# A change to a kernel

A Trainium2 kernel in raw Bass. Each change is traced through the code before it is run; then its result is given, and at the end why.

## The inputs

From the reference program:

~~~python
D_MODEL = 1024
BATCH = 1
SEQ = 512
DEPTH = 1
N_HEADS_A = D_MODEL // 128
HEAD_DIM_A = 64
A_QK_WIDTH = N_HEADS_A * 2 * HEAD_DIM_A
A_V_WIDTH = N_HEADS_A * 2 * HEAD_DIM_A
N_HEADS_B = D_MODEL // 128
DK_B = 128
DV_B = 128
B_QK_WIDTH = N_HEADS_B * DK_B
B_V_WIDTH = N_HEADS_B * DV_B
CONV_B = 4
CHUNK_B = 64
N_BRANCH = 2
D_FF = ((8 * D_MODEL // 3 + 127) // 128) * 128
CONV_FF = 3
D_PLE = 256
N_BUCKETS = 32
MAX_DISTANCE = 128
Q_BLOCK = 128
EPS = 1e-6
NEG_INF = -1e30
SPLITS = (A_QK_WIDTH, A_QK_WIDTH, A_V_WIDTH, B_QK_WIDTH, B_QK_WIDTH, B_V_WIDTH, B_V_WIDTH, N_HEADS_B, N_HEADS_B, N_BRANCH * D_MODEL)
D_IN = sum(SPLITS)
kernel_name = "hybrid_diffattn_gdn_convffn_block"
_drawn_inputs = setup_inputs
def setup_inputs(seed: int = 0) -> dict:
    key = jax.random.key(seed)
    ks = jax.random.split(key, 26)
    f32 = jnp.float32
    nrm = lambda k, shape, s: jax.random.normal(k, shape, f32) * s
    gain = lambda k, shape: 1.0 + 0.02 * jax.random.normal(k, shape, f32)
    dt = jnp.exp(jax.random.uniform(ks[10], (DEPTH, N_HEADS_B), f32, math.log(1e-3), math.log(1e-1)))
    return {
        "x": nrm(ks[0], (BATCH, SEQ, D_MODEL), 1.0),
        "p": nrm(ks[1], (DEPTH, BATCH, SEQ, D_PLE), 1.0),
        "w_in": nrm(ks[2], (DEPTH, D_MODEL, D_IN), D_MODEL ** -0.5),
        "attn_norm": gain(ks[3], (DEPTH, D_MODEL)),
        "qnorm_a": gain(ks[4], (DEPTH, HEAD_DIM_A)),
        "knorm_a": gain(ks[5], (DEPTH, HEAD_DIM_A)),
        "lam_a": nrm(ks[6], (DEPTH, 4, HEAD_DIM_A), 0.1),
        "subln_a": gain(ks[7], (DEPTH, 2 * HEAD_DIM_A)),
        "rel_bias": nrm(ks[8], (N_BUCKETS, N_HEADS_A), 0.3),
        "conv_b": nrm(ks[9], (DEPTH, CONV_B, 2 * B_QK_WIDTH + B_V_WIDTH), CONV_B ** -0.5),
        "a_log_b": jnp.log(jax.random.uniform(ks[11], (DEPTH, N_HEADS_B), f32, 1.0, 16.0)),
        "dt_bias_b": dt + jnp.log(-jnp.expm1(-dt)),
        "onorm_b": gain(ks[12], (DEPTH, DV_B)),
        "w_br_a": nrm(ks[13], (DEPTH, A_V_WIDTH, D_MODEL), A_V_WIDTH ** -0.5),
        "w_br_b": nrm(ks[14], (DEPTH, B_V_WIDTH, D_MODEL), B_V_WIDTH ** -0.5),
        "w_out": nrm(ks[15], (DEPTH, D_MODEL, D_MODEL), D_MODEL ** -0.5),
        "ffn_norm": gain(ks[16], (DEPTH, D_MODEL)),
        "w_up": nrm(ks[17], (DEPTH, D_MODEL, 2 * D_FF), D_MODEL ** -0.5),
        "conv_ff": nrm(ks[18], (DEPTH, CONV_FF, 2 * D_FF), CONV_FF ** -0.5),
        "conv_ff_bias": nrm(ks[19], (DEPTH, 2 * D_FF), 0.01),
        "w_down": nrm(ks[20], (DEPTH, D_FF, D_MODEL), D_FF ** -0.5),
        "ple_norm": gain(ks[21], (DEPTH, D_MODEL)),
        "w_ple_gate": nrm(ks[22], (DEPTH, D_MODEL, D_MODEL), D_MODEL ** -0.5),
        "w_ple_proj": nrm(ks[23], (DEPTH, D_PLE, D_MODEL), D_PLE ** -0.5),
    }
def setup_inputs(seed=0):
    import zlib
    import numpy as np
    out = dict(_drawn_inputs(seed))
    spreads = {}
    factors = {'attn_norm': 3.555,
     'qnorm_a': 7.974,
     'knorm_a': 6.906,
     'subln_a': 52.531,
     'onorm_b': 42.52,
     'ffn_norm': 12.279,
     'conv_ff_bias': 24.311,
     'ple_norm': 200.0,
     'rel_bias': 4.738,
     'p': 8.0,
     'w_ple_gate': 8.0,
     'w_ple_proj': 8.0}
    for name, (base, spread) in spreads.items():
        noise = np.random.default_rng([zlib.crc32(name.encode()), seed]).standard_normal(out[name].shape)
        drawn = base * np.exp(spread * noise) if base else spread * noise
        out[name] = __import__('jax').numpy.asarray(drawn.astype(out[name].dtype))
    for name, factor in factors.items():
        out[name] = (out[name] * factor).astype(out[name].dtype)
    return out
~~~

## The kernel

This version passes the check below. Parts that the changes do not touch are left out, as marked.

~~~python
import math
from contextlib import ExitStack
import numpy as np
import concourse.bass as bass
from concourse import mybir
F32 = mybir.dt.float32
F32R = mybir.dt.float32r
ALU = mybir.AluOpType
ACT = mybir.ActivationFunctionType
AX_X = mybir.AxisListType.X
P = 128
T = 512
NT = T // P
D = 1024
KD = D // P
H = 8
HEAD = 64
SUB = 32
# ... lines 19 to 25 stand in the diff
PLE = 256
KP = PLE // P
PIECE = 2
EPS = 1e-6
NEG = -1e30
LAM_INIT = 0.8 - 0.6 * math.exp(0.0)
COLS = {"qa": 0, "ka": D, "va": 2 * D, "qb": 3 * D, "kb": 4 * D, "vb": 5 * D, "zb": 6 * D,
        "ba": 7 * D, "g0": 7 * D + 16, "g1": 8 * D + 16}
C_ID, C_CUM, C_HALF, C_ONES, C_MASK = range(5)
C_PICK = 5 * P
C_HOT = C_PICK + 16
LINE = 384
CONST_COLS = C_HOT + LINE
PA_ATTN, PA_FFN, PA_PLE, PA_CONV, PA_QN, PA_KN, PA_SUB, PA_ON = 0, 8, 16, 24, 120, 121, 122, 123
PA_TAP = (128, 128 + 44, 256)
PA_FBIAS = 256 + 44
def constants():
    c = np.zeros((P, CONST_COLS), np.float32)
    j, i = np.meshgrid(np.arange(P), np.arange(P), indexing="ij")
    def put(n, a):
        c[:, n * P:(n + 1) * P] = a
    put(C_ID, j == i)
    put(C_CUM, j <= i)
    put(C_HALF, j // HEAD == i // HEAD)
    put(C_ONES, np.ones((P, P)))
    put(C_MASK, np.where(j <= i, 0.0, NEG))
    r = 255 - np.arange(LINE)[::-1]
    n = np.maximum(r, 0)
    big = 16 + (np.log(np.maximum(n, 1) / 16) / math.log(128 / 16) * 16).astype(np.int64)
    bucket = np.where(n < 16, n, np.minimum(big, 31))
    hot = np.zeros((33, LINE), np.float32)
    hot[np.where(r >= 0, bucket, 32), np.arange(LINE)] = 1.0
    hot[31] -= 1.0
    c[0:33, C_HOT:] = hot
    c[:, C_PICK:C_HOT] = np.arange(P)[:, None] % 16 == np.arange(16)[None, :]
    return c
class Chunk:
    def __init__(self, number, slot, arrival, bank, uses):
        self.number = number
        self.slot = slot
        self.arrival = arrival
        self.bank = bank
        self.uses = uses
class Segment:
    def __init__(self, stream, turns, slots, banks):
        self.first, self.turns, self.slots, self.banks = stream.count, turns, slots, banks
        self.slot0, self.bank0 = dict(stream.slot), dict(stream.bank)
        stream.count += turns * len(slots)
        for s in slots:
            stream.slot[s] = stream.slot.get(s, 0) + turns
        for b in banks:
            stream.bank[b] = stream.bank.get(b, 0) + turns
    def at(self, n, turn=0):
        turn, n = turn + n // len(self.slots), n % len(self.slots)
        s, b = self.slots[n], self.banks[n]
        return Chunk(turn * len(self.slots) + (self.first + n), s,
                     turn * self.slots.count(s) + (self.slot0.get(s, 0) + self.slots[:n].count(s) + 1),
                     b, turn * self.banks.count(b) + (self.bank0.get(b, 0) + self.banks[:n].count(b)))
FIRST = ("qa", "ka", "va")
TURN = ("qb", "vb", "qa", "ka", "va", "zb")
LATE = ("qb", "vb", "zb")
KEY_BANKS = (5, 6, 7)
HEAD_BANKS = (1, 0, 2)
AHEAD = {"qa": 2, "ka": 2, "va": 2, "qb": 1, "vb": 1, "zb": 1}
class Stream:
    def __init__(self):
        self.count, self.slot, self.bank = 0, {}, {3: 1}
        self.ba = Segment(self, 1, [0], [0])
        def heads(n):
            k = self.count - 1
            return Segment(self, 1, [(self.count + i) % 4 for i in range(n)], [HEAD_BANKS[(k + i) % 3] for i in range(n)])
        self.keys = heads(H)
        self.first = heads(len(FIRST))
        self.lead = heads(len(TURN))
        self.heads = [heads(len(TURN)) for _ in range(H - 2)]
# ... lines 101 to 107 stand in the diff
        for name, n in FFN_ORDER:
            if name == "up":
                self.up[n] = Segment(self, FFN_PARTS[n] // 2, slots, four)
            else:
                self.down[n] = Segment(self, KD // 4, slots, four)
        self.ple = Segment(self, KD // 2, slots, four)
FFN_PARTS = (8, 8, 6)
FFN_FIRST = (0, 8, 16)
FFN_ORDER = (("up", 0), ("up", 1), ("down", 0), ("up", 2), ("down", 1), ("down", 2))
FFN_HALF = (0, 1, 0)
def build(nc, x, p, w_in, attn_norm, qnorm_a, knorm_a, lam_a, subln_a, rel_bias, conv_b, a_log_b,
          dt_bias_b, onorm_b, w_br_a, w_br_b, w_out, ffn_norm, w_up, conv_ff, conv_ff_bias, w_down,
          ple_norm, w_ple_gate, w_ple_proj, consts, out):
    stream = Stream()
    ctx = ExitStack()
    with ctx:
        def sb(name, shape, dt=F32, stack=ctx):
            return stack.enter_context(nc.sbuf_tensor(name, shape, dt))
        sems = {}
        def sem(name):
            if name not in sems:
                sems[name] = ctx.enter_context(nc.semaphore(name))
            return sems[name]
        raw = [sb(f"w_raw{s}", [P, KD, P]) for s in range(4)]
        whi = [sb(f"w_hi{s}", [P, KD, P], F32R) for s in range(4)]
        wlo = [sb(f"w_lo{s}", [P, KD, P], F32R) for s in range(4)]
        hn_hi = sb("hn_hi", [P, KD, T], F32R)
        hn_lo = sb("hn_lo", [P, KD, T], F32R)
        sq = sb("sq", [P, C_HOT])
        pt = sb("pt", [P, 3 * P])
        sums_r = sb("sums_r", [P, 2, P], F32R)
        sm = sb("sm", [P, 64])
        def const(n):
            return sq[:, n * P:(n + 1) * P]
        ident, cum, half, ones, mask = map(const, range(5))
        pick = sq[:, C_PICK:C_HOT]
        LOW, UP = slice(0, HEAD), slice(HEAD, P)
        def strip(b):
            return slice(SUB * b, SUB * (b + 1))
        room = ExitStack()
        mx_hi = sb("mx_hi", [P, KD, T], F32R, room)
        mx_lo = sb("mx_lo", [P, KD, T], F32R, room)
        room.close()
        room = ExitStack()
        u0, u1, s0, tn, vr0, vr1 = (sb(n, [P, T], F32, room) for n in ("u0", "u1", "s0", "tn", "vr0", "vr1"))
        p_tok = sb("p_tok", [P, NT, PLE], F32, room)
# ... lines 154 to 262 left out
        high_ready, low_ready, product_ready = sem("w_high"), sem("w_low"), sem("product")
# ... lines 264 to 281 left out
        def _(sp):
            def load(c, w, col0, k=KD, row0=0):
                if not isinstance(c.number, int):
                    split = sp.to_reg(c.number - 3)
                    sp.wait_ge(sem("consts_in"), 16)
                    sp.wait_ge(low_ready, split)
                elif c.number > 3:
                    sp.wait_ge(low_ready, c.number - 3)
# ... lines 290 to 340 left out
            for h in range(H - 2):
                for n, name in enumerate(TURN):
                    if n == 2:
                        rows_of(h + 1)
                    load(stream.heads[h].at(n), w_in0, h * P + (COLS[name] + AHEAD[name] * P))
# ... lines 346 to 349 left out
            for seg, gate, branch in ((stream.mix_a, COLS["g0"], bra0), (stream.mix_b, COLS["g1"], brb0)):
# ... lines 351 to 382 left out
            with sp.Fori(0, KD - 1) as n:
                sp.wait_ge(sem("y_ready"), n + 1)
                sp.dma_start(out[0, :, bass.ds(n * P, P)].rearrange("(t p) c -> p t c", p=P),
                             y_tok[:, :, bass.ds(n * P, P)]).then_inc(sem("stored"), 16)
            for half_ in range(2):
                ts = slice(2 * half_, 2 * half_ + 2)
                sp.wait_ge(sem("y_ready"), KD + half_)
                sp.dma_start(out[0, half_ * T // 2:(half_ + 1) * T // 2, (KD - 1) * P:D].rearrange("(t p) c -> p t c", p=P),
                             y_tok[:, ts, (KD - 1) * P:D]).then_inc(sem("stored"), 16)
            sp.wait_ge(sem("stored"), 16 * (KD + 1))
        @block.gpsimd
        def _(pool):
            def split(c, k=KD):
                pool.wait_ge(high_ready, c.number + 1)
                for k0 in range(0, k, PIECE):
                    ks = slice(k0, min(k0 + PIECE, k))
                    ins = pool.tensor_tensor(wlo[c.slot][:, ks, :], raw[c.slot][:, ks, :],
                                             whi[c.slot][:, ks, :].bitcast(F32), ALU.subtract)
                ins.then_inc(low_ready, 1)
            def both(c):
                if isinstance(c.number, int):
                    come, multiplied = c.arrival * 16, c.number - 3
                else:
                    come, multiplied = pool.to_reg(c.arrival * 16), pool.to_reg(c.number - 3)
                    pool.wait_ge(sem("consts_in"), 16)
                pool.wait_ge(arrived[c.slot], come)
                if not isinstance(multiplied, int) or multiplied > 0:
                    pool.wait_ge(product_ready, multiplied)
                pool.tensor_copy(whi[c.slot][:, :, :], raw[c.slot][:, :, :]).then_inc(high_ready, 1)
                split(c)
            pool.memset(o_a[:, 1:H + 1, :], 0.0).then_inc(sem("xf_set"), 1)
            pool.wait_ge(arrived[0], 16)
            pool.tensor_copy(whi[0][:, :, 0:16], raw[0][:, :, 0:16]).then_inc(high_ready, 1)
            pool.wait_ge(high_ready, 1)
            pool.tensor_tensor(whi[0][:, :, 16:32], raw[0][:, :, 0:16], whi[0][:, :, 0:16].bitcast(F32),
                               ALU.subtract).then_inc(low_ready, 1)
            for n in range(H):
                both(stream.keys.at(n))
            for c in [stream.first.at(n) for n in range(len(FIRST))] + [stream.lead.at(n) for n in range(len(TURN))]:
                both(c)
            def query_scale(h):
                pool.wait_ge(sem("a_r"), h * 2 + 1)
                pool.wait_ge(sem("a_scores"), h * 4 + 1)
                pool.tensor_tensor(qa[:, :], qa_raw[:, :], sqr[0][:, :], ALU.mult).then_inc(sem("q_scaled"), 1)
            for h in range(H - 2):
                for n in range(len(TURN)):
                    both(stream.heads[h].at(n))
                    if h > 0 and n == 1:
                        query_scale(h + 1)
                    if h == 0 and n == 0:
                        pool.wait_ge(sem("turned_back"), 2)
                        pool.wait_ge(low_ready, stream.heads[0].at(0).number + 1)
                        for b in range(2):
                            pool.tensor_copy(xf[strip(b), :, strip(b)], li[strip(b), :, :]).then_inc(sem("xf_set"), 1)
                            pool.wait_ge(sem("xf_set"), b + 2)
            for n in range(len(LATE)):
                both(stream.late.at(n))
                if n == 1:
                    query_scale(H - 1)
            for n in range(13):
                both(stream.mix_a.at(n))
            for n in range(13, 16):
                split(stream.mix_a.at(n))
            segments = [(stream.mix_b, [KD] * 4), (stream.out, [KD] * 4)]
            for name, part in FFN_ORDER:
                if name == "up":
                    segments.append((stream.up[part], [KD] * 4))
                else:
                    segments.append((stream.down[part], [FFN_PARTS[part]] * 4))
            segments.append((stream.ple, [KD, KP] * 2))
            for seg, ks in segments:
                with pool.Fori(0, seg.turns) as n:
                    for q in range(4):
                        split(seg.at(q, n), ks[q])
        @block.tensor
        def _(pe):
            for name in ("a_turned", "a_scores"):
                pe.sem_inc(sem(name), 1)
            def gemm(c, x_hi, x_lo, k=KD, x0=0, more=None, ready=None):
                pe.wait_ge(low_ready, c.number + 1)
                if not isinstance(c.uses, int) or c.uses > 0:
                    pe.wait_ge(bank_free[c.bank], c.uses)
                acc = bank[c.bank][:, :]
                for i in range(k):
                    if ready is not None:
                        pe.wait_ge(sem(ready[0]), ready[1] + i + 1)
                    for n, (w, xx) in enumerate(((whi, x_hi), (whi, x_lo), (wlo, x_hi))):
                        last = i == k - 1 and n == 2
                        mm = pe.matmul(acc, w[c.slot][:, i, :], xx[:, x0 + i, :],
                                       start=(i == 0 and n == 0), stop=last)
                    if i < k - 1:
                        yield
                if more is not None:
                    mm = more(acc)
                mm.then_inc(product_ready, 1)
                yield
            def run(*gens):
                for g in gens:
                    for _ in g:
                        pass
            class Fill:
                def __init__(self, *gens):
                    self.gens = list(gens)
                def step(self, n=1):
                    for _ in range(n):
                        while self.gens:
                            try:
                                next(self.gens[0])
                                break
                            except StopIteration:
                                self.gens.pop(0)
# ... lines 494 to 520 left out
            def gate_products(i):
                pe.wait_ge(low_ready, 1)
# ... lines 523 to 646 left out
            def pair_low(g):
                b = (5, 7)[g]
                pe.wait_ge(sem("turned_back"), 1)
                for n in range(HALF):
                    m = g * HALF + n
                    at = slice(n * SUB, (n + 1) * SUB)
                    pe.matmul(bank[b][strip(1), at], dd[strip(0), m, SUB:2 * SUB], dd[strip(0), m, 0:SUB],
                              start=True, stop=True)
                    mm = pe.matmul(bank[b][strip(3), at], dd[strip(2), m, SUB:2 * SUB], dd[strip(2), m, 0:SUB],
                                   start=True, stop=True)
                mm.then_inc(sem("inverse_u"), 1)
# ... lines 658 to 704 left out
            def lead_turn(at, fill):
                f = Fill(*fill)
                f.step(1)
                scores(0, 0)
                f.step(6)
                turn_w(0, 0)
                f.step(1)
                scores(0, 1)
                f.step(8)
                turn_w(0, 1)
                f.step(1)
                scores(0, 2)
                f.step(8)
                turn_w(0, 2)
                f.step(1)
                scores(0, 3)
                k_turn(0)
                f.step(8)
                qk_sum(1, 0, at("qa"))
                turn_w(0, 3)
                v_turn(0)
                f.step(2)
                attend(0)
                f.step(3)
                attention_sum(0)
                f.step(2)
                qk_sum(1, 1, at("ka"))
                f.rest()
            def turn(h, at, fill, attention=True, more_a=True, steps=STEPS):
                a = h + 1
                f = Fill(*fill)
                before, scan = steps
                if attention:
                    scores(a, 0)
                else:
                    pe.wait_ge(sem("oa_done"), H + 1)
                f.step(before[0])
                pe.wait_ge(sem("q_silu"), h + 1)
                if h > 0:
                    pe.wait_ge(sem("ob_scaled"), h)
                    pe.wait_ge(sem("ob_sq"), h)
                else:
                    pe.wait_ge(sem("k_copied"), 1)
                for t in range(NT):
                    s = slice(t * P, (t + 1) * P)
                    mm = pe.matmul(tiles(6)[:, t, :], key(h)[:, s], qb[:, s], start=True, stop=True)
# ... lines 751 to 763 stand in the diff
                if attention:
                    scores(a, 1)
                pe.wait_ge(sem("vb_ready"), h + 1)
                pe.wait_ge(sem("qk_read"), h + 1)
                for t in range(NT):
# ... lines 769 to 775 stand in the diff
                    f.step(3)
                else:
                    f.step(before[3])
                if attention:
                    turn_w(a, 1)
                f.step(before[4])
                if attention:
                    scores(a, 2)
                    k_turn(a)
                if h < 2:
                    half_low(h)
                elif h < H // 2:
                    halves(h)
                f.step(before[5])
                if attention:
                    turn_w(a, 2)
                if h == 0:
                    half_high(0)
                if h == 1:
                    halves(1)
                f.step(before[6])
                if attention:
                    scores(a, 3)
                f.step(before[7])
                if more_a:
                    qk_sum(h + 2, 0, at("qa"))
                pe.wait_ge(sem("xf_ready"), min(h + 1, H // 2))
                pe.wait_ge(sem("xf_set"), 3)
                pe.wait_ge(sem("turned_read"), h + 1)
                pe.matmul(tiles(7)[:, 0, :], xf[:, h * NT, :], vbt[:, 0, :], start=True, stop=True).then_inc(sem("v_mm"), 1)
                if attention:
                    turn_w(a, 3)
                    v_turn(a)
                for t in range(NT):
                    ts = slice(t * P, (t + 1) * P)
                    if t > 0:
                        pe.wait_ge(sem("state"), h * 3 + t)
                        pe.matmul(tiles(7)[:, t, :], key(h)[:, ts], state[:, :], start=True, stop=True).then_inc(sem("ks"), 1)
                        pe.matmul(bank[6][:, ts], state[:, :], qeg[:, t, :], start=True, stop=False, skip_group_check=True)
                        f.step(scan[t][2])
                        pe.wait_ge(sem("v_rest"), h * 3 + t)
                        pe.matmul(tiles(7)[:, t, :], xf[:, h * NT + t, :], vbt[:, t, :], start=True, stop=True).then_inc(sem("v_mm"), 1)
                    f.step(scan[t][0])
                    pe.wait_ge(sem("vnew"), h * NT + (t + 1))
                    if t == 0 and h > 0:
                        pe.wait_ge(sem("ob_sum_read"), h)
                    if t < NT - 1:
                        pe.matmul(bank[5][:, 0:P], kdec[:, t, :], us[:, t, :], start=True, stop=True).then_inc(sem("kv"), 1)
                    if t == 0 and attention:
# ... lines 825 to 829 left out
                    if t == 0 and attention:
                        attend(a)
                    if attention and t == (1 if halves_oa(a) else 2):
# ... lines 833 to 835 left out
                if attention:
# ... lines 837 to 843 left out
            for h in range(H - 2):
                turn(h, place(stream.heads[h], TURN), fill_of(stream.heads[h], TURN), steps=STEPS if h > 0 else STEPS_FIRST)
            turn(H - 2, place(stream.late, LATE), fill_of(stream.late, LATE) + [gemm(stream.mix_a.at(q, 0), hn_hi, hn_lo) for q in range(2)],
                 more_a=False, steps=STEPS_LATE)
# ... lines 848 to 854 left out
            f = turn(H - 1, None, fill, attention=False, more_a=False, steps=STEPS_LAST)
# ... lines 856 to 867 left out
            mix(stream.mix_b, 0, ob_hi, ob_lo, ready=("o_split", H))
            with pe.Fori(1, KD // 2) as n:
                mix(stream.mix_b, n, ob_hi, ob_lo)
# ... lines 871 to 934 left out
        def _(act):
# ... lines 936 to 946 left out
            def high(c):
                act.wait_ge(arrived[c.slot], c.arrival * 16)
                if not isinstance(c.number, int) or c.number > 3:
                    act.wait_ge(product_ready, c.number - 3)
                done(nc.scalar.activation(whi[c.slot][:, :, :], raw[c.slot][:, :, :], ACT.Copy), high_ready, c.number + 1)
# ... lines 952 to 982 left out
            def prep_qk(h, n, c):
                dst = (qa_raw, ka_raw)[n]
                act.wait_ge(product_ready, c.number + 1)
# ... lines 986 to 1005 left out
            def prep_v(h, c):
                act.wait_ge(product_ready, c.number + 1)
# ... lines 1008 to 1024 left out
            def softmax(h, i):
                w = (i + 1) * P
                act.wait_ge(sem("a_nmax"), h * 4 + (i + 1))
                act.wait_ge(sem("a_turned"), h * 4 + i + 1)
                for j in range(2):
                    done(nc.scalar.activation(pr[j][:, 0:w], bank[3 + j][:, 0:w], ACT.Exp,
                                              bias=ast[:, 2 + j:3 + j], scale=-1.0, accum_out=ast[:, 4 + j:5 + j]),
                         "a_exp", h * 8 + (2 * i + j + 1) + 1)
            def keep_w(h, i):
                act.wait_ge(sem("a_turned"), h * 4 + (i + 1) + 1)
                done(nc.scalar.activation(wT[:, 0:i + 1, i * P:(i + 1) * P], tiles(3)[:, 0:i + 1, :], ACT.Copy),
                     "a_wT", h * 4 + (i + 1))
# ... lines 1037 to 1039 left out
            def first_tap(h, n, c):
                act.wait_ge(product_ready, c.number + 1)
# ... lines 1042 to 1063 left out
            def gate_z(h, c):
                s = silu[1][:, :]
                act.wait_ge(product_ready, c.number + 1)
# ... lines 1067 to 1153 left out
                act.wait_ge(sem("oa_sum"), h + 1)
                rsqrt(pr[1][:, :], bank[4][:, :], 1.0 / P, "oa_r", h + 1)
            def pair_copy(g):
                b = (5, 7)[g]
                act.wait_ge(sem("inverse_u"), g + 1)
                m = slice(g * ROWS // 2, (g + 1) * ROWS // 2)
                nc.scalar.activation(dd[strip(1), m, 0:SUB], groups(b, SUB)[strip(1), :, :], ACT.Copy)
                done(nc.scalar.activation(dd[strip(3), m, 0:SUB], groups(b, SUB)[strip(3), :, :], ACT.Copy), "inverse_ui", g + 1)
            def half_copy(g):
                b = (5, 7)[g % 2]
                act.wait_ge(sem("inverse_u"), g + 3)
                done(nc.scalar.activation(lt6[UP, 8 * g:8 * g + 8, :], groups(b, HEAD)[UP, :, :], ACT.Copy), "inverse_ui", g + 3)
            def lead_turn(at):
                softmax(0, 0)
                keep_w(0, 0)
                first_tap(0, 0, at("qb"))
                softmax(0, 1)
                keep_w(0, 1)
                first_tap(0, 2, at("vb"))
                head_exps(0)
                softmax(0, 2)
                silu_exp(0, 0)
                keep_w(0, 2)
                k_copy(0)
                prep_qk(1, 0, at("qa"))
                softmax(0, 3)
                silu_exp(0, 2)
                keep_w(0, 3)
                v_copy(0)
                prep_r(1, 0, at("qa"))
                first_decay()
                attention_square(0)
                prep_qk(1, 1, at("ka"))
                square_q(0)
                attention_root(0)
                prep_r(1, 1, at("ka"))
                prep_v(1, at("va"))
            def high_a(chunks):
                for k in chunks:
                    act.wait_ge(sem("oa_done"), k + 2)
                    done(nc.scalar.activation(oa_hi[:, k, :], o_a[:, k, :], ACT.Copy), "o_high", k + 1)
            def turn(h, at, gate_at, attention=True, more_a=True):
                a = h + 1
                if not attention:
                    high_a(range(H - 1, H))
                if attention:
# ... lines 1200 to 1215 stand in the diff
                    keep_w(a, 1)
                    if h == 0:
                        place_columns()
                    silu_exp(a, 0)
                    if h < 2:
                        half_copy(h)
                    elif h < H // 2:
                        if h + 1 < H // 2:
                            half_copy(h + 1)
                        half_take(h)
                    softmax(a, 2)
                    first_tap(a, 2, at("vb"))
                    head_exps(a)
                    keep_w(a, 2)
                    if h == 1:
                        half_copy(2)
                    if h < 2:
                        half_take(h)
                    k_copy(a)
                    if more_a:
                        prep_qk(h + 2, 0, at("qa"))
                    square_q(a)
                    softmax(a, 3)
                    silu_exp(a, 2)
                    keep_w(a, 3)
                    v_copy(a)
                    if more_a:
                        prep_r(h + 2, 0, at("qa"))
                    if not more_a:
                        high_a(range(2))
                    attention_square(a)
                    if more_a:
                        prep_qk(h + 2, 1, at("ka"))
                    decay_exp(a)
                    if not more_a:
                        high_a(range(2, 4))
                    attention_root(a)
                    if not more_a:
                        high_a(range(4, H - 1))
                else:
                    gate_a(0)
                    gate_a(1)
                if more_a:
                    prep_r(h + 2, 1, at("ka"))
                act.wait_ge(sem("ob_mm"), h + 1)
                if h > 0:
# ... lines 1262 to 1267 left out
                if not attention:
                    gate_a(2)
                    gate_a(3)
            def gate_a(n):
                c, g = stream.mix_a.at(n % 2, n // 2), sqr[n % 2][:, :]
                act.wait_ge(product_ready, c.number + 1)
# ... lines 1274 to 1302 left out
            places = [place(stream.lead, TURN)] + [place(stream.heads[h], TURN) for h in range(H - 2)] + [place(stream.late, LATE)]
# ... lines 1304 to 1307 left out
            turn(H - 1, None, places[H - 1], attention=False, more_a=False)
            ob_r(H - 1)
            def mix(seg, n, made, used, ahead, own=2):
                for q in range(2):
                    c = seg.at(q, n)
                    act.wait_ge(product_ready, c.number + 1)
# ... lines 1314 to 1318 left out
                if own == 0:
                    act.wait_ge(low_ready, seg.at(5, n).number)
# ... lines 1321 to 1330 left out
            with act.Fori(0, KD // 2) as n:
                mix(stream.mix_b, n, "gb_made", "gb_used", 2)
# ... lines 1333 to 1395 left out
        def _(dve):
# ... lines 1397 to 1532 left out
            def lower(h):
                b, d, m = KEY_BANKS[h % 3], decs[h % 2], slice(h * NT, (h + 1) * NT)
                dve.wait_ge(sem("kk"), h + 1)
                dve.wait_ge(sem("key_dec"), h + 1)
                V.tensor_tensor(lt6[LOW, m, :], tiles(b)[LOW, :, UP], d[LOW, :, UP], ALU.mult)
                V.tensor_tensor(dd[LOW, m, :], tiles(b)[LOW, :, LOW], d[LOW, :, LOW], ALU.mult)
                done(V.tensor_tensor(dd[UP, m, :], tiles(b)[UP, :, UP], d[UP, :, UP], ALU.mult), "lower", h + 1)
            def wide(t):
                return t[:, :, :].rearrange("p i j -> p (i j)")
            def gather():
                dve.wait_ge(sem("diagonals"), H)
                link(V.transpose(li[:, :, :], dd[:, :, 0:SUB].rearrange("p n i -> p i n")))
                done(V.transpose(ksum[:, :], wide(li)[:, 0:SUB * SUB:SUB + 1]), "k_sums", 1)
            def scale_rows():
                dve.wait_ge(sem("k_root"), 1)
                link(V.tensor_tensor(kz[:, :].rearrange("p (h t) -> p h t", t=NT), kz[:, :].rearrange("p (h t) -> p h t", t=NT),
                                     gates[:, G_BETA, :, :].rearrange("p t h -> p h t"), ALU.mult))
                link(V.transpose(kzb[:, :], kz[:, :]))
                V.tensor_copy(wide(xs)[:, 0:SUB * SUB:SUB + 1], kzb[:, :])
                link(V.tensor_tensor(li[:, :, :], li[:, :, :], kzb[:, :].unsqueeze(2).to_broadcast([P, SUB, SUB]), ALU.mult))
            def substitute(j0, j1):
                for j in range(j0, j1):
                    n, w = SUB - 1 - j, j + 1
                    part = prod[:, 0:n * w].rearrange("p (i c) -> p i c", c=w)
                    link(V.tensor_tensor(part, li[:, w:SUB, j:w].to_broadcast([P, n, w]),
                                         xs[:, j:w, 0:w].to_broadcast([P, n, w]), ALU.mult))
                    link(V.tensor_tensor(xs[:, w:SUB, 0:w], xs[:, w:SUB, 0:w], part, ALU.subtract))
            def turn_back():
                dve.wait_ge(sem("xf_set"), 1)
                done(V.transpose(dd[:, :, 0:SUB].rearrange("p n c -> p c n"), xs[:, :, :].rearrange("p i c -> p c i")),
                     "turned_back", 1)
            def turn_again():
                done(V.transpose(li[:, :, :].rearrange("p n i -> p i n"), xs[:, :, :]), "turned_back", 2)
            def pair_turn(g):
                m = slice(g * ROWS // 2, (g + 1) * ROWS // 2)
                dve.wait_ge(sem("placed"), 3 + g)
                done(V.transpose(xf[strip(1), m, HEAD:HEAD + SUB], xf[strip(0), m, SUB:2 * SUB]), "pairs", g + 1)
            def first_mask():
                dve.wait_ge(sem("dec"), 1)
                link(V.tensor_tensor(dec[:, :, :], dec[:, :, :], cum.unsqueeze(1).to_broadcast([P, NT, P]), ALU.mult))
            def finish_ob(h):
                dve.wait_ge(sem("ob_r"), h + 1)
                done(V.tensor_tensor(dyn(o_b, h), dyn(o_b, h), sqo[:, :], ALU.mult), "ob_done", h + 2)
            def attention_scale(h):
                dve.wait_ge(sem("oa_r"), h + 1)
                done(V.scalar_tensor_tensor(out=dyn(o_a, h),
# ... lines 1579 to 1590 stand in the diff
                steps(conv(0, 0, at("qb")))
                maxima(0, 2)
                substitute(10, 12)
                combine(0, 2)
                steps(conv(0, 2, at("vb")))
                maxima(0, 3)
                steps(finish_silu(0, 0))
                substitute(12, 13)
                combine(0, 3)
                substitute(13, 20)
                prep(1, 0)
                substitute(20, 27)
                steps(finish_silu(0, 2))
                attention_scale(0)
# ... lines 1605 to 1611 stand in the diff
                     "kb_read", h + 1)
            def turn(h, at, attention=True, more_a=True):
                a = h + 1
# ... lines 1615 to 1630 stand in the diff
                    key_decays(h)
                if attention:
# ... lines 1633 to 1640 stand in the diff
                if attention:
                    combine(a, 1)
                    if h == 0:
                        pair_turn(0)
                        pair_turn(1)
                        key_decays(h)
                    steps(conv(a, 0, at("qb")))
                    maxima(a, 2)
                    steps(finish_silu(a, 0))
                    combine(a, 2)
                    steps(conv(a, 2, at("vb")))
                    maxima(a, 3)
                    if more_a:
                        low_qk(h + 2, 0)
                    combine(a, 3)
                    finish_z(h)
                else:
                    finish_ob(h - 1)
                    finish_z(h)
                side = []
                if attention:
                    side = finish_silu(a, 2)
                    if not more_a:
                        side += [lambda k=k: low_a((k,)) for k in range(NT - 1)]
                else:
                    side = [lambda: None] + [lambda q=q: mix_a(q, stream.mix_a.at(2 + q), sqr[q]) for q in range(2)]
                if more_a:
                    side += [lambda: low_oa(a), lambda: low_qk(h + 2, 1)]
                dve.wait_ge(sem("v_mm"), h * NT + 1)
                done(V.tensor_copy(us[:, 0, :], tiles(7)[:, 0, :]), "vnew", h * NT + 1)
                for t in range(NT):
                    if t > 0:
                        dve.wait_ge(sem("ks"), h * 3 + t)
                        done(V.scalar_tensor_tensor(out=vbt[:, t, :], in0=tiles(7)[:, t, :],
                                                    scalar=gates[:, G_EXP, t, h:h + 1], in1=vbt[:, t, :],
                                                    op0=ALU.mult, op1=ALU.subtract), "v_rest", h * 3 + t)
                        dve.wait_ge(sem("v_mm"), h * NT + t + 1)
                        done(V.tensor_scalar(us[:, t, :], tiles(7)[:, t, :], -1.0, None, ALU.mult), "vnew", h * NT + t + 1)
                    if side:
                        side.pop(0)()
                    if t < NT - 1:
                        dve.wait_ge(sem("kv"), h * 3 + (t + 1))
                        if t == 0:
                            done(V.tensor_copy(state[:, :], bank[5][:, 0:P]), "state", h * 3 + 1)
                            if attention:
                                decay(a)
# ... lines 1687 to 1690 left out
                if attention:
# ... lines 1692 to 1699 left out
                if attention and not more_a:
                    low_a(range(NT - 1, 5))
# ... lines 1702 to 1704 left out
            def low_a(chunks):
                dve.wait_ge(sem("a_out"), H)
                for k in chunks:
                    dve.wait_ge(sem("o_high"), k + 1)
                    done(V.tensor_tensor(oa_lo[:, k, :], o_a[:, k, :], oa_hi[:, k, :].bitcast(F32), ALU.subtract),
                         "o_split", k + 1)
            def mix_a(n, c, gate):
                dve.wait_ge(sem("ga_made"), n + 1)
                dve.wait_ge(product_ready, c.number + 1)
# ... lines 1714 to 1718 left out
            dve.wait_ge(product_ready, c.number + 1)
# ... lines 1720 to 1759 left out
            for h in range(H - 2):
                turn(h, place(stream.heads[h], TURN))
            turn(H - 2, place(stream.late, LATE), more_a=False)
            turn(H - 1, None, attention=False, more_a=False)
# ... lines 1764 to 1774 left out
            def mix_b_turn(n):
                for q in range(2):
                    c, k = stream.mix_b.at(2 + q, n), n * 2 + q
                    dve.wait_ge(sem("gb_made"), n * 2 + (q + 1))
                    dve.wait_ge(product_ready, c.number + 1)
# ... lines 1780 to 1801 left out
            for n in range(KD):
# ... lines 1803 to 1807 left out
                dve.wait_ge(product_ready, c.number + 1)
# ... lines 1809 to 1824 left out
            def up_pair(part, pair):
                f = FFN_FIRST[part] + pair
                def scaled(q, v):
                    c = stream.up[part].at(2 * pair + q)
                    dve.wait_ge(product_ready, c.number + 1)
# ... lines 1830 to 1847 left out
            for name, part in FFN_ORDER:
# ... lines 1849 to 1859 left out
                else:
                    def down_turn(n, part=part):
                        for q in range(4):
                            c = stream.down[part].at(q, n)
                            dve.wait_ge(product_ready, c.number + 1)
# ... lines 1865 to 1870 left out
                    else:
                        for k in range(KD):
                            c = stream.down[part].at(k)
                            dve.wait_ge(product_ready, c.number + 1)
# ... lines 1875 to 1880 left out
            def gated(n, q):
                k = n * 2 + q
                g, c = stream.ple.at(2 * q, n), stream.ple.at(2 * q + 1, n)
                dve.wait_ge(product_ready, g.number + 1)
# ... lines 1885 to 1891 left out
                dve.wait_ge(product_ready, c.number + 1)
# ... lines 1893 to 1932 left out
~~~

## The check

Each version is built for the chip and then run in the instruction-level simulator with its race detector on. The run must end, and the outputs must be finite and agree with the reference within bounds. A version can fail by a data race, a semaphore race, a deadlock, NaN or inf, wrong values, a read of memory that it has not written, or a refusal by the build. The simulator fills memory that was never written with NaN and refuses most reads of bytes that still belong to an earlier tile.

## Change 1, to the kernel above

~~~diff
--- before.py
+++ after.py
@@ -19,7 +19,7 @@
 ROWS = 4 * H
 STEPS = ((2, 3, 1, 8, 1, 8, 1, 9), ((1, 1), (1, 1, 1), (1, 1, 1), (1, 1, 1)))
 STEPS_FIRST = ((2, 4, 1, 9, 1, 8, 1, 8), ((1, 1), (1, 1, 1), (1, 1, 1), (1, 1, 1)))
-STEPS_LATE = ((2, 3, 1, 7, 1, 8, 1, 8), ((0, 0), (1, 1, 1), (1, 1, 1), (1, 1, 1)))
+STEPS_LATE = ((2, 3, 1, 8, 1, 8, 1, 7), ((0, 0), (1, 1, 1), (1, 1, 1), (1, 1, 1)))
 STEPS_LAST = ((2, 3, 2, 7, 1, 5, 1, 3), ((1, 1), (2, 2, 2), (2, 2, 2), (2, 2, 2)))
 FF = 2816
 KF = FF // P
@@ -101,7 +101,7 @@
         self.late = heads(len(LATE))
         slots, four = [(self.count + i) % 4 for i in range(4)], [0, 1, 2, 3]
         self.mix_a = Segment(self, KD // 2, slots, [2, 1, 3, 0])
-        self.mix_b = Segment(self, KD // 2, slots, four)
+        self.mix_b = Segment(self, KD // 2, slots, [1, 2, 0, 3])
         self.out = Segment(self, KD // 4, slots, four)
         self.up = [None] * 3
         self.down = [None] * 3
@@ -751,13 +751,9 @@
                 mm.then_inc(sem("qk"), 1)
                 if h > 0 and not halves_ob(h - 1):
                     ob_sum(h - 1)
-                f.step(before[1] - 1 if h == 0 else before[1])
+                f.step(before[1])
                 if h > 0 and halves_ob(h - 1):
                     ob_sum(h - 1)
-                if h == 0:
-                    pair_low(0)
-                    f.step(1)
-                    pair_low(1)
                 if attention:
                     turn_w(a, 0)
                 f.step(before[2])
@@ -769,7 +765,10 @@
                     mm = pe.transpose(tiles(6)[:, t, :], vb[:, t * P:(t + 1) * P], ident)
                 mm.then_inc(sem("vb_T"), 1)
                 if h == 0:
-                    f.step(before[3] - 5)
+                    pair_low(0)
+                    f.step(1)
+                    pair_low(1)
+                    f.step(before[3] - 6)
                     pair_high(0)
                     f.step(2)
                     pair_high(1)
@@ -1200,16 +1199,17 @@
                     softmax(a, 0)
                 if h == 0:
                     place_rows()
-                    pair_copy(0)
-                    pair_copy(1)
                 if attention:
                     keep_w(a, 0)
                 if h > 0:
                     ob_r(h - 1)
                 gate_z(h, gate_at("zb"))
+                if h == 0:
+                    pair_copy(0)
+                    pair_copy(1)
                 if attention:
+                    softmax(a, 1)
                     first_tap(a, 0, at("qb"))
-                    softmax(a, 1)
                     if h == 0:
                         pair_sign(0)
                         pair_sign(1)
@@ -1579,12 +1579,13 @@
                                             in0=bank[3][:, :], scalar=gsub, in1=pr[1][:, :],
                                             op0=ALU.mult, op1=ALU.mult), "oa_done", h + 2)
             def lead_turn(at):
-                substitute(0, 5)
+                substitute(0, 1)
                 prep(0, 1)
+                substitute(1, 3)
                 maxima(0, 0)
-                substitute(5, 7)
+                substitute(3, 6)
                 combine(0, 0)
-                substitute(7, 8)
+                substitute(6, 8)
                 maxima(0, 1)
                 substitute(8, 10)
                 combine(0, 1)
@@ -1605,7 +1606,6 @@
                 first_mask()
                 prep(1, 1)
                 substitute(27, 31)
-                turn_back()
             def key_decays(h):
                 dve.wait_ge(sem("k_copied"), h + 1)
                 done(V.tensor_tensor(kdec[:, :, :], kT[:, :, :], gcols(G_KD, h).to_broadcast([P, NT, P]), ALU.mult),
@@ -1615,16 +1615,20 @@
                 if attention:
                     maxima(a, 0)
                 if h == 0:
-                    turn_again()
+                    turn_back()
                 if h > 0 and halves_ob(h - 1):
                     low_ob(h - 1)
                 if attention:
                     combine(a, 0)
+                else:
+                    low_a(range(5, 7))
+                if h == 0:
+                    turn_again()
                 dve.wait_ge(sem("qk"), h + 1)
                 dve.wait_ge(sem("dec"), h + 1)
                 done(V.tensor_tensor(flat(at_), bank[6][:, :], flat(dec), ALU.mult), "qk_read", h + 1)
                 if not attention:
-                    low_a(range(5, 7))
+                    low_a(range(7, H))
                 dve.wait_ge(sem("eg"), h + 1)
                 done(V.tensor_tensor(flat(qeg), qb[:, :], flat(eg), ALU.mult), "qeg", h + 1)
                 if h > 0:
@@ -1633,8 +1637,6 @@
                     maxima(a, 1)
                     if h > 0:
                         finish_ob(h - 1)
-                else:
-                    low_a(range(7, H))
                 dve.wait_ge(sem("vb_T"), h + 1)
                 done(V.tensor_tensor(vbt[:, :, :], tiles(6), kroot[:, h * NT:(h + 1) * NT].unsqueeze(2).to_broadcast([P, NT, P]),
                                      ALU.mult), "turned_read", h + 1)
~~~

### Trace

1. The diff, in order.
 - `STEPS_LATE`: fourth count 7 to 8, eighth 8 to 7 (PE fill, h = 6).
 - `mix_b` banks: `[0,1,2,3]` to `[1,2,0,3]`.
 - PE `turn`: for h = 0 `pair_low(0)`, one step and `pair_low(1)` move from before `turn_w(a, 0)` to after the `vb_T` transposes (banks 5, 7; sems `turned_back`, `inverse_u`).
 - ACT `turn`: `pair_copy(0/1)` moves behind `gate_z`. `softmax(a, 1)` goes before `first_tap(a, 0)` on every attention turn.
 - DVE `lead_turn`: `substitute` is re-cut around `prep(0, 1)`, and `turn_back()` leaves it.
 - DVE `turn`: `turn_back` after `maxima(a, 0)`, `turn_again` after `combine(a, 0)`, `low_a(5,7)` before the `qk` wait, `low_a(7,H)` before the `eg` wait.

2. Fill counts. Late before: 2+3+1+7+1+8+1+8 = 31. After: 2+3+1+8+1+8+1+7 = 31. Cumulative sums are now 2, 5, 6, 14, 15, 23, 24, 31. qb ends at 8, vb at 16, zb at 24, so `mix_a` starts with step 25, inside the eighth count as before. Chunks ahead of late: 1+8+3+6+36 = 54, so the late banks are `HEAD_BANKS[(53+i)%3]` = 2, 1, 0. Its first product, bank 2, needs late qb's bank freed; DVE runs `conv(a, 0)` before `maxima(a, 2)`, well before `combine(a, 3)`. No new circular need.

3. Fill counts for h = 0, `STEPS_FIRST`. Before: (4-1)+1 = 4, then (9-5)+2+3 = 9. After: 4, then 1+(9-6)+2+3 = 9. `before[3] - 6` is 3, not negative. The total holds.

4. `mix_b` banks. `Segment.__init__` adds `turns` = 4 to each of banks 0 to 3 in either order, so `out` and later bases are unchanged. In `at`, `self.banks.count(b)` is 1 and `self.banks[:n].count(b)` is 0, so uses are base + turn. Last trip, n = 3: base + 3 on each bank. Could the release of bank 2 now come from ACT (a gate) after DVE released it, making a semaphore race? Each later product waits `bank_free[c.bank]` at `c.uses`, then increments `product_ready`, which its consumer awaits; consecutive releases of one bank are thus chained. `mix_b_turn` and ACT `mix` fetch `c` by `at`; their reading lines are left out, and `mix_a` already runs with a permuted list.

5. DVE lead. The ranges are 0-1, 1-3, 3-6, 6-8, 8-10, 10-12, 12-13, 13-20, 20-27, 27-31: no gap, no repeat. Each `substitute` pair is linked, so `part` is finished before and after use. VectorE read-after-write without a wait can be stale, as the Trainium skill's VectorE page on perf modes says; `link` around each half keeps that wait.

6. `turn_back` moved. Who needs it before DVE reaches `maxima(1, 0)`? That needs PE `scores(1, 0)`, the first act of PE `turn(0)`. PE and ACT `lead_turn` are printed in full and name no step of the inverse. Pool finishes `both(stream.heads[0].at(0))` before `wait_ge(sem("turned_back"), 2)`, so lead chunks and heads qb are split already. No cycle here.

7. `turn_again` after `combine(1, 0)`. Combine needs `softmax(1, 0)`, which ACT issues before `place_rows`. Even if `place_rows` (left out) waits `turned_back` 2, ACT has already served combine. Pool then resumes and splits vb. PE before vb's first step needs only qb: 2+4+1 = 7 steps, the eighth between the `pair_low` calls. vb starts at the step of 3, after `qk_read` 1, which DVE issues after `turn_again`. Closed by that order.

8. PE, ACT and DVE in turn 0, interleaved. PE: `scores(1,0)`, qk, `turn_w(1,0)`, `scores(1,1)`, waits `vb_ready` 1 and `qk_read` 1, transposes, `pair_low(0)`, qb's eighth step, `pair_low(1)`. ACT: `softmax(1,0)`, `place_rows`, `keep_w(1,0)`, `gate_z(0)`, `pair_copy(0/1)`, `softmax(1,1)`. Would the old `pair_copy` place have hung? ACT would hold `keep_w(1,0)` behind `inverse_u`, which PE now raises only after bank 3 is reused; it now stands after `keep_w`. `gate_z` reads lead's zb, finished by `f.rest()`.

9. `softmax(1,1)` needs `a_nmax` from `maxima(1,1)`, placed on DVE before the `vb_T` wait, and `a_turned` 6: one initial plus four for head 0 plus `turn_w(1,0)`. Met. Then `first_tap` needs qb, issued before `pair_low(1)`, which ACT has already awaited. `pair_high`'s `inverse_ui` comes from `pair_copy`, earlier on ACT than anything behind `pair_high`.

10. Memory of the pair step. Between old and new place PE adds `turn_w` (bank 3), scores (read by softmax from banks 3 and 4) and transposes in `tiles(6)`; banks 5 and 7 are not used between by printed lines. `pair_low` reads `dd` after `turned_back` 1, and `pair_copy` writes `dd` strips 1 and 3 after `inverse_u`. `turn_again` reads `xs` and writes `li`, while pool reads `li` only after `turned_back` 2. Combine for head 0 already ran while `xs` and `li` were live.

11. `softmax(a,1)` before `first_tap(a,0)`, middle and late turns. At `scores(a,1)` PE has made 6 steps; the next 8 finish qb and reach 6 of vb. Those need no release of this qb bank; its next user, ka (or `mix_a` q0), starts at step 25. `turn_w(a,1)` wants `combine(a,1)`, which wants the softmax, now sooner. `conv(a,0)` still follows `combine(a,1)`.

12. Last turn. `low_a(5,7)` needs `o_high` 7, from `high_a(range(4, H - 1))` in ACT turn 6. `low_a(7,8)` needs `o_high` 8, from `high_a(range(H - 1, H))`, first in ACT turn 7, awaiting `oa_done` 9; PE awaits the same value before `qk` 8. ACT's tail of turn 6 awaits `ob_mm` 7, which DVE turn 6 feeds. `low_ob(6)`, if used, still precedes `low_a`. `o_split` keeps the order 5, 6, 7. Where `oa_lo` sits is left out; its writes keep the `a_out` H wait.

13. Weighing. Counts, bank uses and the three-engine order of turn 0 are consistent. The riskiest new access is the PE write of banks 5 and 7 in the moved `pair_low` with its ACT read; `act.wait_ge(sem("inverse_u"), g + 1)` after `keep_w(a, 0)` closes it. Residual doubt lies in left-out aliases and in `place_rows`. The forecast is that the check passes.

Verdict before the run: it passes the check (chance of passing: 82 in 100).

### Result

The version passed the check.

## Why change 1 passed

A near version deadlocked:

~~~text
DeadlockException: Deadlock detected!
simulate(): machine quiescent with 30 timeline(s) still parked — deadlock:
  core 0 I-152: parked on SemWait { wait: SyncWait { sync_type: semaphore, id: 127, ant_name: Some("rows_read"), wait_mode: sem_ge_imm, wait_value: Some(3), wait_reg: None }, receive_overhead_ns: 0 }
  core 0 I-2711: parked on SemWait { wait: SyncWait { sync_type: semaphore, id: 172, ant_name: Some("qk_read"), wait_mode: sem_ge_imm, wait_value: Some(2), wait_reg: None }, receive_overhead_ns: 29 }
[cut]
~~~

From that version to this one:

~~~diff
--- before.py
+++ after.py
@@ -430,7 +430,7 @@
                     if h > 0 and n == 1:
                         query_scale(h + 1)
-                    if h == 0 and n == 2:
+                    if h == 0 and n == 0:
                         pool.wait_ge(sem("turned_back"), 2)
-                        pool.wait_ge(low_ready, stream.heads[0].at(2).number + 1)
+                        pool.wait_ge(low_ready, stream.heads[0].at(0).number + 1)
                         for b in range(2):
                             pool.tensor_copy(xf[strip(b), :, strip(b)], li[strip(b), :, :]).then_inc(sem("xf_set"), 1)
@@ -1202,10 +1202,10 @@
                 if attention:
                     keep_w(a, 0)
+                if h > 0:
+                    ob_r(h - 1)
+                gate_z(h, gate_at("zb"))
                 if h == 0:
                     pair_copy(0)
                     pair_copy(1)
-                if h > 0:
-                    ob_r(h - 1)
-                gate_z(h, gate_at("zb"))
                 if attention:
                     softmax(a, 1)
@@ -1621,8 +1621,8 @@
                 if attention:
                     combine(a, 0)
+                else:
+                    low_a(range(5, 7))
                 if h == 0:
                     turn_again()
-                else:
-                    low_a(range(5, 7))
                 dve.wait_ge(sem("qk"), h + 1)
                 dve.wait_ge(sem("dec"), h + 1)
~~~

The easiest place to break is the guard on `low_a(range(5, 7))` in DVE `turn`. That call first executes `dve.wait_ge(sem("a_out"), H)`, so it asks for 8. In this version it stands under the `else` of `if attention:`, and only `turn(H - 1, None, attention=False, more_a=False)` takes that branch.

In the near version it was the `else` of `if h == 0:`, so turn 1 reached it too. The attention heads still to be done are issued behind that point, so, if `a_out` counts finished heads, it cannot reach 8. The printed lines close the case without it: `low_a` also awaits `o_high` 6 and 7, which only `high_a(range(4, H - 1))` in ACT turn 6 raises. DVE would stop there, ahead of the `done(...)` that raises `qk_read` to 2. The message shows a park on `qk_read` 2, the value PE awaits as `h + 1` in turn 1. The `rows_read` 3 park is likely downstream; its lines are left out, and so are the lines that raise `a_out`. The cut list does not print DVE's own park.

A wait for `qk_read` 2 also means PE had finished turn 0, with its waits for `xf_ready` 1 and `xf_set` 3, so the inverse steps of turn 0 had got through. The moved pool copy and the moved `pair_copy` therefore do not explain this park. The deciding rule comes from the code: an in-order stream must not wait for a count whose producers need its own later work.

On a chip. No chip run of this version is shown, and a pass in the simulator leaves that open.

The trace in hindsight. The forecast was right. Step 12 came nearest: it treats `low_a(5,7)` as last-turn work, with `o_high` 7 and 8 and the `a_out` H wait, all correct on recount. It never quotes the `else` that confines the call there, and step 13 names another place as riskiest.

The fill sums (31, 9), the 54 chunks, `a_turned` 6 and the step 25 start all recount.

Steps 4, 8, 10 and 12 lean on left-out lines: the bank readers, what `scores` awaits and writes, and where `oa_lo` lies. The pass settles for the simulator that `place_rows` and the hidden aliases cause no failure in the check.

To carry over. When a call that waits for an all-heads total sits in an `else` inside a per-head turn, check which `if` owns that `else` and run turn 1 by hand as well as turn 0 and the last.
